# A change to a kernel

A Trainium2 kernel in raw Bass. Each change is traced through the code before it is run; then its result is given, and at the end why.

## The inputs

From the reference program:

~~~python
D_MODEL = 1024
BATCH = 1
SEQ = 512
DEPTH = 1
HEAD_DIM = 64
A_HEADS = 6
A_BRANCHES = ((128, 1), (512, 4), (2048, 16))
B_HEADS = 4
B_KEY_DIM = 32
B_VAL_DIM = 64
B_GATE_RANK = 16
B_GATE_TAU = 16.0
B_CHUNK = 16
C_HEADS = 6
C_BLOCK = 256
C_TOPK = 3
C_QCHUNK = 16
REL_BUCKETS = 32
REL_MAX_DIST = 2048
D_FF = 4 * D_MODEL
EPS = 1e-6
NEG_INF = -1e30
A_WIDTH = A_HEADS * HEAD_DIM
B_QK = B_HEADS * B_KEY_DIM
B_WIDTH = B_HEADS * B_VAL_DIM
C_WIDTH = C_HEADS * HEAD_DIM
MIX_WIDTH = A_WIDTH + B_WIDTH + C_WIDTH
IN_SIZES = (A_WIDTH, A_WIDTH, A_WIDTH, B_QK, B_QK, B_WIDTH, B_WIDTH, B_GATE_RANK, C_WIDTH, C_WIDTH, C_WIDTH)
IN_WIDTH = sum(IN_SIZES)
DEPTH_2 = 2
GRID_W = 64
CTX_LEN = 256
MLA_HEADS = 8
QK_NOPE = 64
QK_ROPE = 32
V_HEAD = 64
Q_LORA = 384
KV_LORA = 256
AXIS_ROPE = QK_ROPE // 2
ROPE_BASE = 10000.0
Q_BLOCK = 128
FNET_GROUPS = 4
FNET_GROUP_W = 64
FNET_W = FNET_GROUPS * FNET_GROUP_W
HYENA_W = 256
HYENA_CONV = 3
FILTER_EMB = 33
FILTER_ORDER = 64
OFF_Q = 0
def setup_inputs(seed=0):
    out = dict(first_inputs(seed))
    for name, value in second_inputs(seed + 1).items():
        if name != "x":
            out[name + "_2"] = value
    return out
def setup_inputs(seed=0):
    import zlib
    import numpy as np
    out = dict(_drawn_inputs(seed))
    spreads = {}
    factors = {'norm1_w': 3.53,
     'gla_b_a': 3.81,
     'gla_norm_w': 8.0,
     'norm2_w': 3.112,
     'final_norm_w': 2.7,
     'ctx_2': 4.752,
     'norm1_g_2': 3.416,
     'q_norm_g_2': 8.0,
     'kv_norm_g_2': 8.0,
     'hy_conv_b_2': 8.0,
     'hy_b1_2': 7.602,
     'hy_freq_2': 8.0,
     'hy_b2_2': 5.654,
     'norm2_g_2': 4.334}
    for name, (base, spread) in spreads.items():
        noise = np.random.default_rng([zlib.crc32(name.encode()), seed]).standard_normal(out[name].shape)
        drawn = base * np.exp(spread * noise) if base else spread * noise
        out[name] = __import__('jax').numpy.asarray(drawn.astype(out[name].dtype))
    for name, factor in factors.items():
        out[name] = (out[name] * factor).astype(out[name].dtype)
    return out
~~~

## The kernel

This version passes the check below. Parts that the changes do not touch are left out, as marked.

~~~python
import math
from contextlib import ExitStack
import numpy as np
import concourse.bass as bass
from concourse import mybir
F32 = mybir.dt.float32
F32R = mybir.dt.float32r
ALU = mybir.AluOpType
ACT = mybir.ActivationFunctionType
AX = mybir.AxisListType
P = 128
D = 1024
KT = D // P
S = 512
SC = 256
T2 = S + SC
# ... lines 17 to 19 left out
B_HEADS, B_DK, B_DV, B_RANK, B_CHUNK, B_TAU = 4, 32, 64, 16, 16, 16.0
# ... lines 21 to 25 left out
MH = 8
NOPE, ROPE = 64, 32
QL, KVL = 384, 256
HY = 256
SLOT = 1024
# ... lines 31 to 36 left out
STRIP = 640
# ... lines 38 to 43 left out
def shape_constants():
# ... lines 45 to 47 left out
    c["row"] = np.tile(np.arange(11) == 5, (P, 1)).astype(f64)
    two = (np.arange(P)[:, None] // 32 % 2) == (np.arange(P)[None, :] // 64)
# ... lines 50 to 52 left out
    c["not_first"] = np.tile((np.arange(S) % B_CHUNK != 0).astype(f64), (P, 1))
# ... lines 54 to 57 left out
    log_a = np.where((dist >= 0) & (times > 0), np.log(np.maximum(times, 1)), NEG)
    c["log_reach"] = np.zeros((P, STRIP))
    c["log_reach"][:A_HEADS] = log_a
    c["log_reach"][A_HEADS:A_HEADS + C_HEADS] = np.where(dist >= 0, 0.0, NEG)
    inv = (np.float32(10000.0) ** (-np.arange(0, 16, 2, dtype=np.float32) / 16)).astype(np.float32)
    tok = np.arange(S)
# ... lines 64 to 80 stand in the diff
def sequence_tables():
    out = {}
    for L, name in ((S, "x"), (SC, "c")):
        t = np.arange(L)
        by_parity = np.concatenate([t[0::2], t[1::2]])
# ... lines 86 to 101 left out
        ang = (np.float32(2.0 * math.pi) * t.astype(np.float32)[:, None] / np.float32(L) * fr).astype(np.float32)
        z = np.concatenate([pos, np.cos(ang), -np.sin(ang)], 1)
        lo, hi = math.log(1e-2) / 1.5, math.log(1e-2) / 0.3
# ... lines 105 to 113 left out
    flat, at = [], {}
    for k, rows in out.items():
        at[k] = (len(flat), len(rows), rows[0].shape[1])
# ... lines 117 to 122 left out
    plan, at = {}, 0
# ... lines 124 to 131 left out
class Ledger:
    def __init__(self, nc, stack, known):
        self.nc, self.stack, self.known = nc, stack, known
        self.sems, self.counts, self.at = {}, {}, {}
    def sem(self, name):
        if name not in self.sems:
            self.sems[name] = self.stack.enter_context(self.nc.semaphore(name))
        return self.sems[name]
    def did(self, name, key):
        assert (name, key) not in self.at, (name, key)
        self.counts[name] = self.counts.get(name, 0) + 1
        self.at[name, key] = self.counts[name]
        return self.sem(name), 1
    def when(self, name, key):
        return self.sem(name), (self.known[name, key] if self.known else 1)
class Dmas:
    def __init__(self, sem):
        self.sem, self.total = sem, 0
    def did(self):
        self.total += 16
        return self.sem, 16
def build(nc, dr, out_t, plan, known):
    with ExitStack() as top:
        led = Ledger(nc, top, known)
        did, when = led.did, led.when
        base = nc.sbuf_base + 31 & ~31
        free_at = [base]
        def keep(name, shape, dtype=F32):
            at = free_at[0]
            free_at[0] = at + (4 * int(np.prod(shape[1:])) + 31 & ~31)
            return nc.alloc_sbuf_tensor_at(name, shape, dtype, offset=at)
        ring = keep("weight_ring", [P, RING, SLOT])
        WS = keep("weight_split", [P, SPLIT_RING, 2, SLOT], F32R)
        squares_at = free_at[0]
# ... lines 166 to 172 stand in the diff
        gain_12 = keep("gain_of_both_norms", [P, KT])
        rs = keep("row_stats", [P, 1])
        small = {name: keep("s_" + name, [P, cols]) for name, cols in (
# ... lines 176 to 178 left out
        def place(name, shape, offset, dtype=F32):
            assert arena + offset + 4 * int(np.prod(shape[1:])) <= nc.sbuf_usable_end, name
            return nc.alloc_sbuf_tensor_at(name, shape, dtype, offset=arena + offset)
# ... lines 182 to 186 left out
        bucket_of = place("c_bucket_of", [P, STRIP], 70656)
        log_reach = place("c_log_reach", [P, STRIP], 73216)
# ... lines 189 to 210 left out
        LAT = place("latents", [P, 5, T2], 0)
        KR = place("k_rope", [P, T2], 15360)
# ... lines 213 to 220 left out
        IN = [place("spectrum_in_" + n, [P, S // P, 512], 43040 + 8192 * i) for i, n in enumerate(("cos", "sin"))]
        FE = place("fourier_even", [P, 512], 59424)
        FA = place("fourier_mid", [P, T2 // P, 512], 61472)
        VH = place("v_heads", [P, 2, MH * 2 * DH], 73760, F32R)
        OC = place("spectrum_odd", [P, 2, 512], 18464)
        PW = place("spectrum_tmp", [P, 512], 22560)
# ... lines 227 to 232 stand in the diff
        mla_st = place("mla_stat", [P, 3, 4], 70688)
        mla_lo = place("mla_low_part", [P, 2, 2 * P], 70752)
        HS_T2 = place("mix_split_2", [P, KT, 2, T2], 0, F32R)[:, :, :, :].rearrange("p k a c -> p a k c")
        G2 = place("hidden_2", [P, 2, 2 * GROUP, T2], 49152, F32R)
        act_tmp_2 = place("hidden_tmp_2", [P, 2, T2], 98304)
# ... lines 238 to 241 left out
        psum = top.enter_context(nc.psum_tensor("psum", [P, 8, 512], F32))
# ... lines 243 to 260 left out
            return x[:, 0:NCHUNK * w].rearrange("p (c w) -> p c w", w=w)
        bank_of = {}
# ... lines 263 to 269 stand in the diff
        late_sem = [led.sem(f"late_ring_{i}") for i in range(3)]
        late_cond_sem = led.sem("late_cond")
        mod_cond = led.sem("mod_cond")
        cond_in_sem, cond_saved_sem = led.sem("cond_in"), led.sem("cond_saved")
        rows_sem = led.sem("bias_rows_saved")
# ... lines 275 to 280 stand in the diff
        def lo_of(j):
            return "split_lo_pool" if j % 3 == 2 else "split_lo_vec"
        FINAL = 3 * P
        def sum_rows(nt, c):
            return FU[0:nt, 0, 0:P] if c == FINAL else SQ[0:nt, 1, c:c + P]
        LAST_APART = {"n1", "n2", "n3", "n3g", "l0n2", "l1n1", "l1n2", "fin"}
        def ring_of(i, a=0, z=SLOT, rows=P):
            return ring[0:rows, i % RING, a:z]
# ... lines 289 to 396 left out
        def streams_of(l):
            return [(0, S, "x")] if l else [(0, S, "x"), (S, T2, "c")]
        def tensor_program(pe):
# ... lines 400 to 414 left out
            def use_load(name, index, width=SLOT, split=False):
                i = len(loads)
                load_at[name, index] = i
                if split:
                    split_at[i] = len(split_use)
                    split_use[split_at[i]] = None
                loads.append((name, index, width, split))
                return i
# ... lines 423 to 844 left out
            def mid(l):
# ... lines 846 to 946 left out
                def back(lo, hi, nm):
                    L = hi - lo
# ... lines 949 to 983 left out
            def attention_2(l):
                tag, RG = f"mla{l}", ranges_of(l)
# ... lines 986 to 1005 stand in the diff
                    for r, (lo, hi) in enumerate(XB):
                        b = take(1, "turn")
# ... lines 1008 to 1016 left out
                def logits(n):
                    u, i = items[n]
                    h, q0, nq, k0, w = units[u]
# ... lines 1020 to 1026 left out
                    nb = 1 if w <= 512 else 2
                    b = take(2, "logits")
                    bank_of[tag, "logits", n] = b
# ... lines 1030 to 1042 stand in the diff
                        freed[b + r] = [(tag + "_act", ("exp", n))]
                def turned(n):
                    u, i = items[n]
# ... lines 1046 to 1055 left out
                def values(hv):
                    u, n0 = halves[hv]
                    h, _, _, k0, w = units[u]
# ... lines 1059 to 1069 left out
                def out_pair():
                    out, tiles = f"out2_{l}", [(m, ("w_out2", (l, m))) for m in range(2)]
                    bs = [take(2, "logits") for _ in tiles]
# ... lines 1073 to 1075 left out
                    yield from product_as_made(out, tiles, HS_T2, RG, lambda i: ((f"mix2_{l}_act", ("hi", i)), mix2_lo(l, i)),
                                               lambda m, r: (out + "_vec", ("add", m, r)), bs, at, MIX2)
# ... lines 1078 to 1099 left out
            def block_2(l):
                RG = ranges_of(l)
# ... lines 1102 to 1121 left out
        def vector_program(ve):
# ... lines 1123 to 1141 left out
                ve.tensor_tensor(buf[:, 0, a:z], buf[:, 0, a:z], tmp[:, a:z], ALU.add).then_inc(*did(tag + "_vec", ("sum", n)))
# ... lines 1143 to 1165 left out
                            ve.tensor_tensor(lo, tmp, hi.bitcast(F32), ALU.subtract).then_inc(*did(tag + "_vec", ("lo", t, r)))
# ... lines 1167 to 1174 left out
                        ve.scalar_tensor_tensor(out=x[:, a:z], in0=x[:, a:z], scalar=gain(t), in1=bank(bank_of[tag, "spread"] + r, z - a),
                                                op0=ALU.mult, op1=ALU.mult).then_inc(*did(tag + "_vec", ("scaled", t, r)))
# ... lines 1177 to 1254 left out
                    ve.tensor_tensor_scan(Bc[:, :], C["not_first"][:, :], la[:, :], 0.0, ALU.mult, ALU.add).then_inc(*did("gla_vec", "b"))
# ... lines 1256 to 1336 left out
                ve.scalar_tensor_tensor(out=att_p[i][:, :], in0=bank(bank_of["att", "logits", n], w), scalar=DH ** -0.5,
                                        in1=ST[:, u % 2, 384 - i * P:384 - i * P + w], op0=ALU.mult, op1=ALU.add).then_inc(*did("att_vec", ("bias", n)))
# ... lines 1339 to 1350 left out
                ve.tensor_copy(prob_columns(u, i), bank(bank_of["att", "turn", n], (i + 1) * P).rearrange("p (t q) -> p t q", q=P)).then_inc(*did("att_vec", ("probT", n)))
# ... lines 1352 to 1357 left out
                ve.tensor_copy(mix_1((5 if g else 0) + h // 2)[r0:r0 + DH], two(psum[r0:r0 + DH, bank_of["att", "values", u], :])).then_inc(*did("att_vec", ("mix", u)))
# ... lines 1359 to 1370 left out
                def keep(i):
                    if IN1.index(i) % 2:
                        ve.wait_ge(*when("gemm", ("in1", i)))
                        for name, key in in1_home_free(i):
                            ve.wait_ge(*when(name, key))
                        ve.tensor_copy(*in1_kept(i, bank_of["in1", i])).then_inc(*did("in1_vec", ("keep", i)))
# ... lines 1377 to 1445 left out
                                ve.tensor_tensor(x, ps, x, ALU.add).then_inc(*did(tag + "_vec", ("add", m, r)))
# ... lines 1447 to 1450 left out
            def mlp(tag, w1, w2, HS, G, act_tmp, ranges, gate, work, sums, gained=None):
                hi = ranges[-1][1]
                for g in range(NGROUP + 1):
# ... lines 1454 to 1465 left out
                    if g > 0:
                        for m in range(0, KT, 2):
                            stage(*w2(g - 1, m // 2))
                            for i in range(2):
                                for r, (a, z) in enumerate(ranges):
# ... lines 1471 to 1474 left out
                                    x, ps = X[:, m + i, a:z], psum[:, bank_of[tag, "down", g - 1, m + i] + r, 0:z - a]
                                    if gate is None:
                                        ve.tensor_tensor(x, ps, x, ALU.add).then_inc(*did(tag + "_vec", ("down", g - 1, m + i, r)))
# ... lines 1478 to 1494 left out
            def between_blocks():
                ve.wait_ge(*when("n3_pe", "sums"))
                ps = psum[:, bank_of["n3", "sums"], :]
# ... lines 1498 to 1520 left out
                        ve.tensor_scalar(d, ps, vec(bias_name, 0, 64), vec(f"ffr_{l}", 0, 64), ALU.add, ALU.mult).then_inc(*did(tag + "_vec", ("sine", which)))
                        magic = 1.5 * 2 ** 23
                        ve.wait_ge(*when(tag + "_vec", ("sine", which)))
                        ve.tensor_scalar(n_, d, 1.0 / (2 * math.pi), magic, ALU.mult, ALU.add).then_inc(*did(tag + "_vec", ("turns", which)))
                        ve.wait_ge(*when(tag + "_vec", ("turns", which)))
                        ve.tensor_scalar(n_, n_, magic, None, ALU.subtract).then_inc(*did(tag + "_vec", ("whole", which)))
# ... lines 1527 to 1533 left out
                            ve.scalar_tensor_tensor(out=d, in0=n_, scalar=-c, in1=d, op0=ALU.mult, op1=ALU.add).then_inc(*did(tag + "_vec", ("less", which, i)))
                        ve.wait_ge(*when(tag + "_vec", ("less", which, 2)))
                        ve.tensor_scalar(d, d, 3.1415925, -3.1415925, ALU.min, ALU.max).then_inc(*did(tag + "_vec", ("angle", which)))
# ... lines 1537 to 1565 left out
                                ve.tensor_tensor(fh1[:, :], fh1[:, :], fraw[:, j, :], ALU.add).then_inc(*did(tag + "_vec", ("abs", t)))
# ... lines 1567 to 1570 left out
            def in_projection_2(l):
                RG, streams = ranges_of(l), streams_of(l)
# ... lines 1573 to 1578 left out
                def conv(i, j):
                    for r, (a, z) in enumerate(RG):
                        ps = psum[:, bank_of[tag, i] + r, 0:z - a]
# ... lines 1582 to 1587 left out
                def make_z(i):
                    ve.wait_ge(*when(tag + "_vec", ("after", 4 + i, len(RG) - 1)))
                    ve.tensor_tensor(U[:, 2 + i, 0:hi_all], U[:, 2 + i, 0:hi_all], U[:, 4 + i, 0:hi_all], ALU.mult).then_inc(*did(tag + "_vec", ("z", i)))
                def rope_key(i):
                    a, z = XB[0]
                    ps = psum[:, bank_of[tag, i], 0:z - a]
# ... lines 1594 to 1603 stand in the diff
                        conv(i, j)
                        return
                    if kind == "rope":
                        rope_key(i)
                        return
                    dst = LAT if kind == "latent" else FU
                    for r, (a, z) in enumerate(in2_span(l, i)):
                        if (i + r) % 2:
                            ve.wait_ge(*when("gemm", (tag, i)))
                            ve.tensor_copy(dst[:, j, a:z], psum[:, bank_of[tag, i] + r, 0:z - a]).then_inc(*did(tag + "_vec", ("keep", i, r)))
# ... lines 1614 to 1646 left out
            def mid(l):
                tag, in2 = f"mid{l}", f"in2_{l}"
                streams = streams_of(l)
                def halves(t):
                    up = FA[:, t + (2 if t < 4 else 1), :]
                    ps = bank(bank_of[tag, "mid", t])
                    ve.wait_ge(*when(tag + "_act", ("mid", t + (2 if t < 4 else 1))))
                    ve.wait_ge(*when(tag + "_pe", ("mid", t)))
                    ve.tensor_tensor(FA[:, t, :], ps, up, ALU.add).then_inc(*did(tag + "_vec", ("plus", t)))
                    ve.wait_ge(*when(tag + "_vec", ("plus", t)))
                    ve.tensor_tensor(up, ps, up, ALU.subtract).then_inc(*did(tag + "_vec", ("less", t)))
# ... lines 1658 to 1681 left out
                        ve.tensor_copy(IN[1][:, t, 0:HY], IN[0][:, t, 0:HY]).then_inc(*did(tag + "_vec", ("z_in", nm, t)))
                def combine(nm, f, cs):
                    ps, odd, x = bank(bank_of[tag, "spectrum", nm, f][cs]), OC[:, cs, :], spectrum(nm, f, cs)
# ... lines 1685 to 1691 left out
                    ve.tensor_tensor(x[:, 0, :], ps, odd, ALU.add).then_inc(*did(tag + "_vec", ("plus_odd", nm, f, cs)))
                    a, b = (ps, odd) if cs == 0 else (odd, ps)
                    ve.tensor_tensor(x[:, 1, :], a, b, ALU.subtract).then_inc(*did(tag + "_vec", ("less_odd", nm, f, cs)))
# ... lines 1695 to 1703 left out
                        ve.tensor_tensor(rr, re[:, :, 0:HY], re[:, :, HY:512], ALU.mult).then_inc(*did(tag + "_vec", ("y_rr", nm, f)))
                        combine(nm, f, 1)
                        ve.wait_ge(*when(tag + "_vec", ("less_odd", nm, f, 1)))
                        ve.tensor_tensor(ii, im[:, :, 0:HY], im[:, :, HY:512], ALU.mult).then_inc(*did(tag + "_vec", ("y_ii", nm, f)))
                        ve.tensor_tensor(ri, re[:, :, 0:HY], im[:, :, HY:512], ALU.mult).then_inc(*did(tag + "_vec", ("y_ri", nm, f)))
                        ve.wait_ge(*when(tag + "_vec", ("y_ii", nm, f)))
                        ve.tensor_tensor(rr, rr, ii, ALU.subtract).then_inc(*did(tag + "_vec", ("y_real", nm, f)))
                        ve.tensor_tensor(ir, im[:, :, 0:HY], re[:, :, HY:512], ALU.mult).then_inc(*did(tag + "_vec", ("y_ir", nm, f)))
# ... lines 1712 to 1718 left out
                        ve.tensor_tensor(Y[:, 2 * f, 0, :], rr[:, 0, :], rr[:, 1, :], ALU.add).then_inc(*did(tag + "_vec", ("y_plus", nm, f)))
                        ve.tensor_tensor(Y[:, 2 * f + 1, 0, :], rr[:, 0, :], rr[:, 1, :], ALU.subtract).then_inc(*did(tag + "_vec", ("y_re", nm, f)))
                        ve.wait_ge(*when(tag + "_vec", ("y_ir", nm, f)))
                        ve.tensor_tensor(ri, ri, ir, ALU.add).then_inc(*did(tag + "_vec", ("y_imag", nm, f)))
                        ve.wait_ge(*when(tag + "_vec", ("y_imag", nm, f)))
                        ve.tensor_tensor(Y[:, 2 * f, 1, :], ri[:, 0, :], ri[:, 1, :], ALU.subtract).then_inc(*did(tag + "_vec", ("y_less", nm, f)))
                        ve.tensor_tensor(Y[:, 2 * f + 1, 1, :], ri[:, 0, :], ri[:, 1, :], ALU.add).then_inc(*did(tag + "_vec", ("y_im", nm, f)))
                def back(si, lo, hi, nm):
                    L = hi - lo
# ... lines 1728 to 1733 left out
                    for ct in range(2):
# ... lines 1735 to 1741 left out
                        ve.tensor_tensor(H2[:, 6 + ct, lo:hi], U[:, ct, lo:hi], z, ALU.mult).then_inc(*did(tag + "_vec", ("hyena", nm, ct)))
# ... lines 1743 to 1757 left out
            def attention_2(l):
                tag, RG = f"mla{l}", ranges_of(l)
                units, items, halves = mla_units(l), mla_items(l), mla_halves(l)
# ... lines 1761 to 1783 stand in the diff
                        if h > 2:
                            ve.wait_ge(*when(tag + "_pe", ("logits", last_logits[h - 3])))
                        ve.tensor_copy(KH[0:64, h % 3, lo:hi], psum[0:64, bank_of[tag, "k", p, r], 0:hi - lo]).then_inc(*did(tag + "_vec", ("k", p, r)))
                        yield
                def feed(n):
                    u, i = items[n]
                    h, k0 = units[u][0], units[u][3]
# ... lines 1791 to 1799 left out
                def exps(n):
                    w, nb = units[items[n][0]][4], 1 if units[items[n][0]][4] <= 512 else 2
                    ve.wait_ge(*when(tag + "_pe", ("logits", n)))
                    if n > 2:
                        ve.wait_ge(*when(tag + "_act", ("prob", n - 3)))
                    ve.tensor_reduce(mla_st[:, n % 3, 0:1], bank(bank_of[tag, "logits", n], w, nb), AX.X, ALU.max, negate=True).then_inc(*did(tag + "_vec", ("max", n)))
# ... lines 1806 to 1839 left out
            def block_2(l):
                RG = ranges_of(l)
# ... lines 1842 to 1863 left out
        def scalar_program(ac):
# ... lines 1865 to 1885 left out
            def root(tag, nt, n, factor=1):
                ac.wait_ge(*when(tag + "_pe", "sums"))
                ac.activation(sum_rows(nt, 0), psum[0:nt, bank_of[tag, "sums"], 0:P], ACT.Sqrt, bias=vec("eps", 0 if factor == 1 else 1, nt),
                              scale=factor / n).then_inc(*did(tag + "_act", ("root", 0)))
# ... lines 1890 to 1978 left out
            def mixers():
# ... lines 1980 to 2003 left out
                def keep(i):
                    if IN1.index(i) % 2 == 0:
                        ac.wait_ge(*when("gemm", ("in1", i)))
                        for name, key in in1_home_free(i):
                            ac.wait_ge(*when(name, key))
                        ac.copy(*in1_kept(i, bank_of["in1", i])).then_inc(*did("in1_act", ("keep", i)))
# ... lines 2010 to 2062 left out
                split_mix_1(KT - 1)
            def split_mix(l, i):
                att, t, hi = f"mla{l}", MIX2[i], ranges_of(l)[-1][1]
# ... lines 2066 to 2072 stand in the diff
                if i == 6:
                    ac.wait_ge(*when(att + "_pe", ("turned", n, mla_turns(l, n)[-1][0])))
                if t < 4:
                    hv = max(v for v, (u, _) in enumerate(mla_halves(l)) if mla_units(l)[u][0] <= 2 * t + 1)
                    ac.wait_ge(*when(att + "_vec", ("mix", hv)))
                ac.copy(mix2_part(0, i, hi), H2[:, t, 0:hi]).then_inc(*did(f"mix2_{l}_act", ("hi", i)))
# ... lines 2079 to 2143 left out
            def filters(l):
                yield
                for si, (lo, hi, nm) in enumerate(streams_of(l)):
# ... lines 2147 to 2152 left out
                    for t0 in range(0, nt, 2):
                        for t in (t0, t0 + 1):
# ... lines 2155 to 2158 left out
                            else:
                                ac.wait_ge(*when(tag + "_pool", ("minus", t)))
# ... lines 2161 to 2163 left out
            def in_projection_2(l):
                RG = ranges_of(l)
# ... lines 2166 to 2170 left out
                def evac(i):
                    _, kind, j = IN2[i]
                    for r, (a, z) in enumerate(in2_span(l, i)):
                        ps = psum[:, bank_of[tag, i] + r, 0:z - a]
                        if kind == "conv":
                            ac.wait_ge(*when("gemm", (tag, i)))
                            ac.activation(U[:, j, a:z], ps, ACT.Identity, bias=vecs[:, cb + j:cb + j + 1],
                                          scale=vecs[:, cw + 6 + j:cw + 7 + j]).then_inc(*did(tag + "_act", ("conv", j, r)))
# ... lines 2179 to 2185 stand in the diff
                            ac.copy(dst[:, j, a:z], ps).then_inc(*did(tag + "_act", ("keep", i, r)))
                for i in range(2):
# ... lines 2188 to 2192 left out
                for i in range(2, 14):
# ... lines 2194 to 2196 left out
                    if i == 7:
                        ac.wait_ge(*when(tag + "_vec", "rope_key"))
# ... lines 2199 to 2204 left out
                    if i == 10:
                        ac.wait_ge(*when(f"qn{l}_vec", ("scaled", 2, len(RG) - 1)))
# ... lines 2207 to 2214 left out
            def mid(l):
# ... lines 2216 to 2235 left out
                def put_in(lo, hi, nm):
                    if nm == "c":
                        ac.wait_ge(*when("table", bank_of[tag, "spectrum_load", "x", 1]))
                    for t in range((hi - lo) // P):
                        ac.wait_ge(*when(tag + "_pe", ("z", nm, t)))
                        ac.copy(IN[0][:, t, 0:HY], psum[:, bank_of[tag, "z", nm, t], 0:HY]).then_inc(*did(tag + "_act", ("z_in", nm, t)))
                def multiply_spectra(lo, hi, nm):
                    for f in range(half_tiles(nm)):
                        for cs in range(2):
# ... lines 2245 to 2248 left out
                            ac.copy(OC[:, cs, :], bank(b)).then_inc(*did(tag + "_act", ("odd", nm, f, cs)))
# ... lines 2250 to 2261 left out
            def attention_2(l):
                tag, RG = f"mla{l}", ranges_of(l)
                units, items, halves = mla_units(l), mla_items(l), mla_halves(l)
                last_logits = {}
                for n, (u, i) in enumerate(items):
# ... lines 2267 to 2284 stand in the diff
                        ac.wait_ge(*when(tag + "_vec", ("k", p, r)))
                        if h > 2:
                            ac.wait_ge(*when(tag + "_pe", ("logits", last_logits[h - 3])))
                        ac.copy(KH[0:64, h % 3, lo:hi], psum[64:128, bank_of[tag, "k", p, r], 0:hi - lo]).then_inc(*did(tag + "_act", ("k", p, r)))
                        yield
                def feed(n):
                    u, i = items[n]
                    h, k0 = units[u][0], units[u][3]
# ... lines 2293 to 2343 left out
            def block_2(l):
                RG = ranges_of(l)
# ... lines 2346 to 2362 left out
        def gpsimd_program(po):
# ... lines 2364 to 2518 left out
            def mid(l):
                tag, in2 = f"mid{l}", f"in2_{l}"
                streams = streams_of(l)
                def put_in(lo, hi, nm):
# ... lines 2523 to 2527 left out
                    for t in (nt - 2, nt - 1):
                        po.wait_ge(*filter_saved(l, nm, t))
# ... lines 2530 to 2535 stand in the diff
                po.tensor_tensor(FA[:, 0, :], FA[:, 0, :], FA[:, 1, :], ALU.subtract).then_inc(*did(tag + "_pool", ("even", 1)))
                if l == 0:
                    put_in(*streams[1])
            def attention_2(l):
                tag, RG = f"mla{l}", ranges_of(l)
                units, items = mla_units(l), mla_items(l)
                last_logits = {}
# ... lines 2543 to 2553 stand in the diff
                for m in range(KT):
                    stage("w_out1", m)
                normed_split("n2", HS_T1, X1, None)
                mlp("mlp1", lambda f: ("w_ff1", f), lambda g, m: ("w_ff2", (g, m)), act_tmp_1, X1)
            def block_2(l):
# ... lines 2559 to 2564 stand in the diff
                split_mix(l)
                for m in range(KT):
                    stage("w_out2", (l, m))
                normed_split(tag, HS_T2, RG, 1)
                mlp(f"mlp2_{l}", lambda f: ("w_mlp1", (l, f)), lambda g, m: ("w_mlp2", (l, g, m)), act_tmp_2, RG)
# ... lines 2570 to 2572 left out
        def sync_program(sy):
            at = [0]
            def fill(upto):
                while at[0] <= upto and at[0] < len(loads):
# ... lines 2577 to 2579 left out
                    if i >= RING:
# ... lines 2581 to 2583 left out
                        else:
                            sy.wait_ge(*when(*done_with.get(i - RING, ("table", i - RING))))
                    src = dr[name][index % 1000] if name == "tables" else dr[name][index[0]] if name == "w_uv" else dr[name][index]
                    sy.dma_start(ring_of(i, 0, w), src if w == SLOT else src[:, 0:w]).then_inc(ring_sem[i % RING], 16)
# ... lines 2588 to 2651 left out
def tiles(w, cols):
    return slots_of(w[:, cols])
def lay_out(a):
# ... lines 2655 to 2660 left out
    AQ, AK, AV, BQ, BK, BV, BR, BA, CQ, CK, CV, _ = np.cumsum([0, 384, 384, 384, 128, 128, 256, 256, 16, 384, 384, 384])
# ... lines 2662 to 2673 left out
    swap = np.where(j % 16 < 8, j + 8, j - 8)
    w2 = a["w_in_2"]
    off_kr, off_f = QL + KVL, QL + KVL + ROPE
    st = [P * i for i in range(5)] + [off_f + P * i for i in range(8)]
    pad = np.zeros((D, 64), np.float32)
# ... lines 2679 to 2687 stand in the diff
    d["w_uk"] = np.stack([np.stack([tiles(ukv[l], nope(p)) for p in range(4)]) for l in range(2)])
    d["w_uv"] = np.stack([tiles(ukv[l], vals) for l in range(2)])
    d["w_out2"] = np.stack([np.stack([tiles(a["w_out_2"][l], c) for c in cols(KT)]) for l in range(2)])
    d["w_mlp1"] = np.stack([np.stack([tiles(a["w_mlp1_2"][l], c) for c in cols(FT)]) for l in range(2)])
    d["w_mlp2"] = np.stack([ff2(a["w_mlp2_2"][l]) for l in range(2)])
# ... lines 2693 to 2718 left out
def kernel(**inputs):
# ... lines 2720 to 2722 left out
    def blank():
        nc = bacc.Bacc("TRN2", target_bir_lowering=False, num_devices=1)
        dr = {n: nc.dram_tensor("in_" + n, a.shape, F32, kind="ExternalInput").ap() for n, a in arrays.items()}
        return nc, dr, nc.dram_tensor("out_t", (P, KT, S), F32, kind="ExternalOutput").ap()
    counted = build(*blank(), at, None)
    nc, dr, out_t = blank()
# ... lines 2729 to 2732 left out
~~~

## The check

Each version is built for the chip and then run in the instruction-level simulator with its race detector on. The run must end, and the outputs must be finite and agree with the reference within bounds. A version can fail by a data race, a semaphore race, a deadlock, NaN or inf, wrong values, a read of memory that it has not written, or a refusal by the build. The simulator fills memory that was never written with NaN and refuses most reads of bytes that still belong to an earlier tile.

## Change 1, to the kernel above

~~~diff
--- before.py
+++ after.py
@@ -64,17 +64,18 @@
     ang = np.concatenate([(tok // 64).astype(np.float32)[:, None] * inv, (tok % 64).astype(np.float32)[:, None] * inv], 1)
     j = np.arange(ROPE)
     which = j // 16 * 8 + j % 8
-    c["rope"] = np.zeros((P, S))
-    c["rope"][64:96] = np.cos(ang)[:, which].T
-    c["rope"][96:128] = (np.sin(ang)[:, which] * np.where(j % 16 < 8, -1.0, 1.0)).T
+    c["rope"] = np.tile(np.cos(ang)[:, which].T, (P // ROPE, 1))
+    c["rope_sin"] = np.tile(np.sin(ang)[:, which].T, (P // ROPE, 1))
+    first_half = np.where(np.arange(P) % 16 < 8, 1.0, -1.0)
+    c["sign"] = np.stack([-first_half, first_half], 1)
     g = np.arange(P)
     same = g[:, None] // 64 == g[None, :] // 64
     a = 2 * np.pi * ((g[:, None] % 64) * (g[None, :] % 64) % 64) / 64
     c["dft64"] = np.concatenate([np.cos(a) * same, np.sin(a) * same], 1)
     return {k: v.astype(np.float32) for k, v in c.items()}
-CONSTS = ["ident", "row", "spread", "mean64", "in_chunk", "not_first", "bucket_of", "log_reach", "rope", "dft64"]
+CONSTS = ["ident", "row", "spread", "mean64", "in_chunk", "not_first", "bucket_of", "log_reach", "rope", "rope_sin", "sign", "dft64"]
 CONST_W = {"ident": P, "row": 11, "spread": P, "mean64": P, "in_chunk": P // B_CHUNK, "not_first": S,
-           "bucket_of": STRIP, "log_reach": STRIP, "rope": S, "dft64": 2 * P}
+           "bucket_of": STRIP, "log_reach": STRIP, "rope": S, "rope_sin": S, "sign": 2, "dft64": 2 * P}
 def slots_of(table):
     k, m = table.shape
     return np.ascontiguousarray(table.reshape(k // P, P, m).transpose(1, 0, 2).reshape(P, -1))
@@ -166,7 +167,7 @@
         SQ = keep("squares", [P, 2, T2])
         SQF = keep("shifted", [P, T2])
         X = keep("residual", [P, KT, T2])
-        C = {n: keep("c_" + n, [P, CONST_W[n]]) for n in CONSTS if n not in ("bucket_of", "log_reach")}
+        C = {n: keep("c_" + n, [P, CONST_W[n]]) for n in CONSTS if n not in ("bucket_of", "log_reach", "rope_sin")}
         vecs = keep("vecs", [P, VECS])
         MOD = keep("modulation", [P, 2, 2, 48])
         GS = keep("gain_scale", [P, 2, 2, 2, KT])
@@ -227,6 +228,9 @@
         SP = place("spectrum", [P, 6, 512], 86240)
         Y = place("spectrum_product", [P, S // P, 2, HY], 61472)
         QH = place("q_heads", [P, 3, T2], 18464)
+        q_sin = place("rope_sin", [P, S], 81952)
+        k_sin = SQF[:, 0:S]
+        q_turn = SQ[:, 0, :]
         KH = place("k_heads", [P, 3, T2], 27680)
         mla_p = place("mla_prob", [P, 3, T2], 36896)
         mla_pt = place("mla_probT", [P, 2, 2, T2 // P, 2 * P], 46112, F32R)
@@ -263,7 +267,7 @@
         loads, load_at, split_at, split_use, done_with, next_split = [], {}, {}, {}, {}, {}
         inputs_first, inputs_rest, inputs_strips = (Dmas(led.sem("inputs_" + n)) for n in ("first", "rest", "strips"))
         inputs_context = Dmas(led.sem("inputs_context"))
-        FIRST, REST, THREE = 3 * 16, (5 + 6) * 16, 2 * 16
+        FIRST, REST, THREE = 3 * 16, (5 + 7) * 16, 2 * 16
         x_sem = [led.sem(f"x_{i}") for i in range(4)]
         ring_sem = [led.sem(f"ring_{i}") for i in range(RING)]
         mod_sem = [led.sem(f"mod_ring_{i}") for i in range(4)]
@@ -275,6 +279,7 @@
         strip_sem = [led.sem("strip_load_0"), led.sem("strip_load_1")]
         filter_sem = [led.sem("filter_saved_0"), led.sem("filter_saved_1")]
         filter_load_sem = led.sem("filter_load")
+        k_sin_sem, q_sin_sem = led.sem("k_sin_loaded"), led.sem("q_sin_loaded")
         stored_sem = led.sem("stored")
         def landed(i):
             return ring_sem[i % RING], 16 * (i // RING + 1)
@@ -986,20 +991,20 @@
                 units, items, halves = mla_units(l), mla_items(l), mla_halves(l)
                 pe.wait_ge(*when(f"mid{l}_vec", ("v", 5)))
                 def make_pair(p):
-                    i = use_load("w_uq", (l, p), 2 * 3 * P)
+                    i = use_load("w_uq", (l, p), (1 if p % 2 else 2) * 3 * P)
                     pe.wait_ge(*landed(i))
-                    for h in (2 * p, 2 * p + 1):
+                    for what in ("q",) if p % 2 else ("rope", "q"):
                         for r, (lo, hi) in enumerate(RG):
                             b = take(1, "turn")
-                            bank_of[tag, "q", h, r] = b
+                            bank_of[tag, what, p, r] = b
                             wait_bank(b)
+                            at = 3 if what == "rope" else 0
                             for k in range(3):
-                                m = pe.matmul(psum[:, b, 0:hi - lo], ring_of(i, ((h % 2) * 3 + k) * P, ((h % 2) * 3 + k + 1) * P),
-                                              LAT[:, k, lo:hi], start=k == 0, stop=k == 2)
-                            m.then_inc(*did(tag + "_pe", ("q", h, r)))
-                            freed[b] = [(tag + "_act", ("q", h, r))]
-                            if (h, r) == (2 * p + 1, len(RG) - 1):
-                                done_with[i] = (tag + "_pe", ("q", h, r))
+                                m = pe.matmul(psum[:, b, 0:hi - lo], ring_of(i, (at + k) * P, (at + k + 1) * P), LAT[:, k, lo:hi], start=k == 0, stop=k == 2)
+                            m.then_inc(*did(tag + "_pe", (what, p, r)))
+                            freed[b] = [(tag + "_vec", ("rope", p, r)) if what == "rope" else (tag + "_act", ("q", 2 * p + 1, r))]
+                            if what == "q" and r == len(RG) - 1:
+                                done_with[i] = (tag + "_pe", ("q", p, r))
                             yield
                     i = use_load("w_uk", (l, p), 2 * P)
                     pe.wait_ge(*landed(i))
@@ -1030,13 +1035,17 @@
                     wait_bank(*range(b, b + nb))
                     if i == 0:
                         pe.wait_ge(*when(tag + "_act", ("q", h, len(RG) - 1)))
+                        pe.wait_ge(*when(tag + "_vec", ("q_rope", h)))
                         pe.wait_ge(*when(tag + "_act", ("k", h // 2, 1)))
                         pe.wait_ge(*when(tag + "_vec", ("k", h // 2, 1)))
-                        pe.wait_ge(*when(tag + "_pool", ("k_rope", h)))
+                        if h < 3:
+                            pe.wait_ge(*when(tag + "_pool", ("k_rope", h)))
+                        if k0 == S:
+                            pe.wait_ge(*when(tag + "_pool", ("q_context", h)))
                     q = q0 + P * i
                     for off in range(0, w, 512):
                         pw = min(512, w - off)
-                        m = pe.matmul(psum[:, b + off // 512, 0:pw], QH[0:96, h % 3, q:q + P], KH[0:96, h % 3, k0 + off:k0 + off + pw],
+                        m = pe.matmul(psum[:, b + off // 512, 0:pw], QH[:, h % 3, q:q + P], KH[:, h % 3, k0 + off:k0 + off + pw],
                                       start=True, stop=True)
                     m.then_inc(*did(tag + "_pe", ("logits", n)))
                     for r in range(nb):
@@ -1594,10 +1603,16 @@
                     ve.wait_ge(*when("gemm", (tag, i)))
                     ve.wait_ge(inputs_rest.sem, REST)
                     ve.wait_ge(*when(("n3" if l == 0 else "l1n1") + "_pool", ("lo", 7, 1)))
-                    ve.tensor_tensor(SQ[64:96, 0, 0:S], ps[64:96], C["rope"][64:96, :], ALU.mult).then_inc(*did(tag + "_vec", "rope_cos"))
-                    ve.tensor_tensor(SQ[64:96, 1, 0:S], ps[96:128], C["rope"][96:128, :], ALU.mult).then_inc(*did(tag + "_vec", "rope"))
+                    cos, minus, plus = C["rope"], C["sign"][96:128, 0:1], C["sign"][96:128, 1:2]
+                    ve.tensor_tensor(SQ[64:96, 0, 0:S], ps[64:96], cos[64:96, :], ALU.mult).then_inc(*did(tag + "_vec", "rope_cos"))
+                    ve.scalar_tensor_tensor(out=SQ[96:128, 1, 0:S], in0=ps[96:128], scalar=plus, in1=cos[96:128, :], op0=ALU.mult,
+                                            op1=ALU.mult).then_inc(*did(tag + "_vec", "rope_swapped_cos"))
+                    ve.wait_ge(k_sin_sem, 16 * (l + 1))
+                    ve.tensor_tensor(SQ[96:128, 0, 0:S], ps[64:96], k_sin[64:96, :], ALU.mult).then_inc(*did(tag + "_vec", "rope_sin"))
+                    ve.scalar_tensor_tensor(out=SQ[64:96, 1, 0:S], in0=ps[96:128], scalar=minus, in1=k_sin[96:128, :], op0=ALU.mult,
+                                            op1=ALU.mult).then_inc(*did(tag + "_vec", "rope"))
                     ve.wait_ge(*when(tag + "_vec", "rope"))
-                    ve.tensor_tensor(KR[64:96, a:z], SQ[64:96, 0, 0:S], SQ[64:96, 1, 0:S], ALU.add).then_inc(*did(tag + "_vec", "rope_key"))
+                    ve.tensor_tensor(KR[64:128, a:z], SQ[64:128, 0, 0:S], SQ[64:128, 1, 0:S], ALU.add).then_inc(*did(tag + "_vec", "rope_key"))
                 def evac(i):
                     _, kind, j = IN2[i]
                     if kind == "conv":
@@ -1761,23 +1776,33 @@
                 last_logits = {}
                 for n, (u, i) in enumerate(items):
                     last_logits[units[u][0]] = n
+                def turn_query(h):
+                    p, m = h // 4 * 2, 32 * (h % 4)
+                    x = q_turn[m:m + 32, 0:S]
+                    ve.wait_ge(*when(tag + "_vec", ("rope", p, 0)))
+                    if h > 2:
+                        ve.wait_ge(*when(tag + "_pe", ("logits", last_logits[h - 3])))
+                    ve.tensor_tensor(QH[64:96, h % 3, 0:S], x, C["rope"][m:m + 32, :], ALU.mult).then_inc(*did(tag + "_vec", ("q_cos", h)))
+                    if h == 0:
+                        ve.wait_ge(q_sin_sem, 16 * (l + 1))
+                    ve.tensor_tensor(QH[96:128, h % 3, 0:S], x, q_sin[m:m + 32, :], ALU.mult).then_inc(*did(tag + "_vec", ("q_rope", h)))
                 def make_pair(p):
-                    for h in (2 * p, 2 * p + 1):
+                    if p % 2 == 0:
                         for r, (lo, hi) in enumerate(RG):
-                            if r == 0:
-                                b = bank_of[tag, "q", h, 0]
-                                ve.wait_ge(*when(tag + "_pe", ("q", h, 0)))
-                                if h == 0:
-                                    ve.wait_ge(*when(f"mid{l}_vec", ("hyena", streams_of(l)[-1][2], 1)))
-                                else:
-                                    ve.wait_ge(*when(tag + "_vec", ("q_rope", h - 1)))
-                                if h > 2:
-                                    ve.wait_ge(*when(tag + "_pe", ("logits", last_logits[h - 3])))
-                                ve.tensor_tensor(SQ[64:96, 0, 0:S], psum[64:96, b, 0:S], C["rope"][64:96, :], ALU.mult).then_inc(*did(tag + "_vec", ("q_cos", h)))
-                                ve.tensor_tensor(SQ[64:96, 1, 0:S], psum[96:128, b, 0:S], C["rope"][96:128, :], ALU.mult).then_inc(*did(tag + "_vec", ("q_sin", h)))
-                                ve.wait_ge(*when(tag + "_vec", ("q_sin", h)))
-                                ve.tensor_tensor(QH[64:96, h % 3, 0:S], SQ[64:96, 0, 0:S], SQ[64:96, 1, 0:S], ALU.add).then_inc(*did(tag + "_vec", ("q_rope", h)))
+                            ve.wait_ge(*when(tag + "_pe", ("rope", p, r)))
+                            if p == 0 and r == 0:
+                                ve.wait_ge(*when(f"mid{l}_vec", ("hyena", streams_of(l)[-1][2], 1)))
+                            if p and r == 0:
+                                ve.wait_ge(*when(tag + "_vec", ("q_rope", 2 * p - 1)))
+                            if p and r == 1:
+                                ve.wait_ge(*when(tag + "_pool", ("q_context", 2 * p - 1)))
+                            ve.tensor_copy(q_turn[:, lo:hi], psum[:, bank_of[tag, "rope", p, r], 0:hi - lo]).then_inc(*did(tag + "_vec", ("rope", p, r)))
                             yield
+                    turn_query(2 * p)
+                    yield
+                    turn_query(2 * p + 1)
+                    if l == 0:
+                        yield
                     for r, (lo, hi) in enumerate(XB):
                         h = 2 * p
                         ve.wait_ge(*when(tag + "_pe", ("k", p, r)))
@@ -2066,7 +2091,7 @@
                 n = len(mla_items(l)) - 1
                 if i == 0:
                     ac.wait_ge(*when(att + "_pe", ("k", MH // 2 - 1, 1)))
-                    ac.wait_ge(*when(att + "_pool", ("k_rope", MH - 1)))
+                    ac.wait_ge(*when(att + "_pool", ("k_rope", 2)))
                     ac.wait_ge(*when(f"mid{l}_act", ("fourier", streams_of(l)[-1][2], 0)))
                 if i == 3:
                     ac.wait_ge(*when(att + "_pe", ("logits", n)))
@@ -2179,7 +2204,8 @@
                         elif kind == "rope":
                             if r == 1:
                                 ac.wait_ge(*when("gemm", (tag, i)))
-                                ac.copy(KR[64:96, a:z], ps[64:96]).then_inc(*did(tag + "_act", ("keep", i, r)))
+                                ac.copy(KR[64:96, a:z], ps[64:96]).then_inc(*did(tag + "_act", ("plain", i)))
+                                ac.activation(KR[96:128, a:z], ps[96:128], ACT.Identity, scale=C["sign"][96:128, 1:2]).then_inc(*did(tag + "_act", ("keep", i, r)))
                         elif (i + r) % 2 == 0:
                             dst = LAT if kind == "latent" else FU
                             ac.wait_ge(*when("gemm", (tag, i)))
@@ -2267,18 +2293,17 @@
                     last_logits[units[u][0]] = n
                 ac.wait_ge(*when(f"mid{l}_vec", ("hyena", streams_of(l)[-1][2], 1)))
                 def make_pair(p):
-                    for h in (2 * p, 2 * p + 1):
-                        for r, (lo, hi) in enumerate(RG):
-                            b = bank_of[tag, "q", h, r]
-                            ac.wait_ge(*when(tag + "_pe", ("q", h, r)))
+                    if p % 2 == 0:
+                        for _ in RG:
+                            yield
+                    for r, (lo, hi) in enumerate(RG):
+                        ac.wait_ge(*when(tag + "_pe", ("q", p, r)))
+                        for h in (2 * p, 2 * p + 1):
                             if h > 2:
                                 ac.wait_ge(*when(tag + "_pe", ("logits", last_logits[h - 3])))
-                            if r == 0:
-                                ac.wait_ge(*when(tag + "_vec", ("q_sin", h)))
-                                ac.copy(QH[0:64, h % 3, 0:S], psum[0:64, b, 0:S]).then_inc(*did(tag + "_act", ("q", h, r)))
-                            else:
-                                ac.copy(QH[0:96, h % 3, lo:hi], psum[0:96, b, 0:hi - lo]).then_inc(*did(tag + "_act", ("q", h, r)))
-                            yield
+                            half = psum[64 * (h % 2):64 * (h % 2) + 64, bank_of[tag, "q", p, r], 0:hi - lo]
+                            ac.copy(QH[0:64, h % 3, lo:hi], half).then_inc(*did(tag + "_act", ("q", h, r)))
+                        yield
                     for r, (lo, hi) in enumerate(XB):
                         h = 2 * p + 1
                         ac.wait_ge(*when(tag + "_pe", ("k", p, r)))
@@ -2530,6 +2555,7 @@
                     for c in range(2):
                         po.dma_start(IN[c][:, 0:nt, HY:512], FILTERS[l][nm][:, :, c, :]).then_inc(filter_load_sem, 16)
                 put_in(*streams[0])
+                po.dma_start(q_sin[:, :], dr["c_rope_sin"]).then_inc(q_sin_sem, 16)
                 po.wait_ge(*when(tag + "_vec", ("plus", 1)))
                 po.tensor_tensor(FE[:, :], FA[:, 0, :], FA[:, 1, :], ALU.add).then_inc(*did(tag + "_pool", ("even", 0)))
                 po.wait_ge(*when(tag + "_pool", ("even", 0)))
@@ -2543,11 +2569,19 @@
                 for n, (u, i) in enumerate(items):
                     last_logits[units[u][0]] = n
                 po.wait_ge(*when(f"mid{l}_vec", ("hyena", streams_of(l)[-1][2], 1)))
-                for h in range(MH):
-                    if h > 2:
-                        po.wait_ge(*when(tag + "_pe", ("logits", last_logits[h - 3])))
-                    po.tensor_copy(KH[64:96, h % 3, :], KR[64:96, :]).then_inc(*did(tag + "_pool", ("k_rope", h)))
-                po.wait_ge(*when(tag + "_pool", ("k_rope", MH - 1)))
+                for h in range(3):
+                    po.tensor_copy(KH[64:128, h, :], KR[64:128, :]).then_inc(*did(tag + "_pool", ("k_rope", h)))
+                    if l == 0:
+                        po.memset(QH[96:128, h, S:T2], 0.0).then_inc(*did(tag + "_pool", ("no_turn", h)))
+                if l == 0:
+                    po.wait_ge(*when(tag + "_pool", ("no_turn", 2)))
+                    for h in range(MH):
+                        m = 32 * (h % 4)
+                        po.wait_ge(*when(tag + "_vec", ("rope", h // 4 * 2, 1)))
+                        if h > 2:
+                            po.wait_ge(*when(tag + "_pe", ("logits", last_logits[h - 3])))
+                        po.tensor_copy(QH[64:96, h % 3, S:T2], q_turn[m:m + 32, S:T2]).then_inc(*did(tag + "_pool", ("q_context", h)))
+                po.wait_ge(*when(tag + "_pool", ("q_context", MH - 1) if l == 0 else ("k_rope", 2)))
                 split_lo(load_at["w_out2", (l, 0)] + 1)
             def block_1():
                 mixers()
@@ -2559,6 +2593,8 @@
                 RG = ranges_of(l)
                 tag = f"l{l}n2"
                 normed_split("n3" if l == 0 else "l1n1", HS_2, XB, 1)
+                po.wait_ge(*when(("n3" if l == 0 else "l1n1") + "_pool", ("lo", KT - 1, 1)))
+                po.dma_start(k_sin[64:128, :], dr["c_rope_sin"][64:128, :]).then_inc(k_sin_sem, 16)
                 in_projection_2(l)
                 mid(l)
                 attention_2(l)
@@ -2679,9 +2715,9 @@
     kr = [slots_of(np.concatenate([pad, w2[l][:, off_kr + j], w2[l][:, off_kr + swap]], 1)) for l in range(2)]
     d["w_in2"] = np.stack([np.stack([tiles(w2[l], slice(s, s + P)) for s in st] + [kr[l]]) for l in range(2)])
     uq = a["w_uq_2"]
-    head = lambda h: np.concatenate([96 * h + np.arange(64), 96 * h + 64 + j, 96 * h + 64 + swap])
-    d["w_uq"] = np.stack([np.stack([np.concatenate([tiles(uq[l], head(2 * p)), tiles(uq[l], head(2 * p + 1))], 1)
-                                    for p in range(4)]) for l in range(2)])
+    two_heads = lambda p: np.concatenate([96 * h + np.arange(64) for h in (2 * p, 2 * p + 1)])
+    turns = lambda p: np.concatenate([96 * h + 64 + j for h in range(p // 2 * 4, p // 2 * 4 + 4)])
+    d["w_uq"] = np.stack([np.stack([np.concatenate([tiles(uq[l], two_heads(p)), tiles(uq[l], turns(p))], 1) for p in range(4)]) for l in range(2)])
     ukv = a["w_ukv_2"]
     nope = lambda p: np.concatenate([128 * (2 * p + i) + np.arange(64) for i in range(2)])
     vals = np.concatenate([128 * h + 64 + np.arange(64) for h in range(MH)])
~~~

### Trace

1. The hunks, in order.
- Constants: `rope` becomes cos on 128 rows; `rope_sin` and `sign` [P,2] are new.
- `C` gains `sign`, not `rope_sin`.
- New names: `q_sin` at 81952, `k_sin = SQF[:, 0:S]`, `q_turn = SQ[:, 0, :]`.
- `REST` grows by 16; semaphores `k_sin_sem`, `q_sin_sem`.
- PE `make_pair`: banks "rope" (even p only) and "q" per pair.
- PE `logits`: 128 rows; waits `q_rope`, `k_rope` (h<3), `q_context`.
- Vector `rope_key`: writes `KR[64:128]` through SQ.
- Vector `turn_query` and the `q_turn` copy.
- Scalar `split_mix`: waits `k_rope` 2.
- Scalar `evac`: context `KR[96:128]`.
- Scalar `make_pair`: two halves of one bank.
- Pool: `q_sin` DMA; three KH copies, three memsets, eight `q_context` copies; `k_sin` DMA.
- Host: `w_uq` laid out anew.

2. Is the arithmetic the same? With s = −1 on the first half of each 16, the rotated query is q·cos + s·swap(q)·sin. Since `which` is equal for j and swap(j), the dot product equals Σ q_j cos_j k'_j + Σ q_j sin_j · plus_j · k'_swap(j), where plus = −s.
- Rows 64:96 need k' = k·cos + minus·swap(k)·sin: `rope_cos` plus `rope`, with `minus = -first_half`.
- Rows 96:128 need plus·swap(k)·cos + k·sin, as plus² = 1: `rope_swapped_cos` plus `rope_sin`.
- Context keys are unrotated: rows 96:128 need plus·swap(k), which `scale=C["sign"][96:128, 1:2]` gives.
- Context queries get plain q in 64:96 and the memset zero in 96:128.
All four cases match.

3. Weight layout. `two_heads(p)` has 128 columns, tiled to 3·P slot columns; `turns(p)` follows at 3P..6P, and `at = 3` for "rope". For p=0,1 the turns are heads 0..3, for p=2,3 heads 4..7; `turn_query` uses `h // 4 * 2` and m = 32·(h%4): h=5 gives p=2, m=32, the second head of that group. Odd p loads 384 columns and reads 0..384. `done_with[i]` is the last "q" matmul, issued after the "rope" ones, and the Trainium skill (TensorE: Matmul & The Clock Gate) states matmuls finish in program order. The slot is released correctly.

4. `REST`. `C` grows from 8 to 9 entries, and the count from 11 to 12 transfers. The load loop is left out; the printed counts agree.

5. Operand legality. In `rope_key` each instruction has one PSUM input; the SBUF input and pointer scalar start together (`plus` and `cos` at 96, `minus` and `k_sin` at 96). The final add reads both SQ halves from 64. In `turn_query`, `x`, `rope` and `q_sin` all start at m. Pool touches SBUF only. All starts are 0, 32, 64 or 96.

6. First writes. `k_sin[64:128]` is loaded, and reads are 64:96 and 96:128, behind `wait_ge(k_sin_sem, 16 * (l + 1))`: 16, then 32. `SQ[64:128, 0]` is filled by `rope_cos` and `rope_sin`, `SQ[64:128, 1]` by `rope` and `rope_swapped_cos`; the wait on "rope", the last of the four, precedes the add. `KH[64:128, 0..2]` is written once per layer, and the printed k copies write only `KH[0:64]`, so heads 3..7 reuse it; PE has already waited `k_rope` 0, 1, 2. `QH[96:128, :, S:T2]` is zeroed before `q_context` 0 through the wait on `no_turn` 2. Nothing printed reads unwritten bytes.

7. Where does `q_sin` lie? VH spans 73760 + 2·8·2·64·4 = 81952 (DH = 64); `q_sin` ends at 84000; SP starts at 86240. HS_T2 ends at 49152. G2 (from 49152) covers these bytes, but it is written in the MLP, after the output sum that depends on `q_rope` 7, and read before the next layer's norm. Placements at lines 213–220 and the waits of `put_in` are left out. The read is behind `wait_ge(q_sin_sem, 16 * (l + 1))` at h=0; one DMA per layer, so the count cannot be met early.

8. Does the `k_sin` DMA overwrite SQF while the norm reads it? Pool first waits for its own `("lo", KT - 1, 1)`, the last split of that norm, then issues. Which engine reads SQF in `normed_split` is left out. The printed order is closed by that wait.

9. `q_turn` reuse, l=0.
- p=0, r=0: waits PE `("rope",0,0)` and `hyena`, writes columns 0:512; r=1 writes 512:768.
- Heads 0..3 read 0:512 behind `("rope", 0, 0)`; pool reads 512:768 behind `("rope", 0, 1)`.
- p=2, r=0 waits `q_rope` 3; r=1 waits `q_context` 3. Both are the last readers of their columns.
- l=1 has r=0 only, so `q_context` is never asked for on vector.
Write-after-read is covered on both ranges.

10. QH slots. Head 3 takes slot 0, head 7 slot 1. Vector, scalar and pool each wait `last_logits[h - 3]` before writing, on disjoint rows or columns: scalar 0:64, vector 64:128 × 0:512, pool 64:96 × 512:768. PE waits scalar `("q", h, last r)`, `q_rope` h (which follows `q_cos` on the same counter) and, for `k0 == S`, `q_context` h.

11. PSUM. A "rope" bank is read by vector only and freed on `("rope", p, r)`; a "q" bank by scalar only, freed on `("q", 2p+1, r)`, its second copy. The removed `q_sin` wait kept two engines off one bank; that sharing is gone. In the input projection the key `("keep", i, r)` moves to the later scalar instruction, and "rope" stays the last vector reader of its bank.

12. Yields before the k steps. l=0: PE 4 (even p), 2 (odd); scalar 2+2, 2; vector 2+1+1, 1+1. l=1: PE 2, 1; scalar 2, 1; vector 1+1, 1. The three engines agree.

13. A cycle? Scalar now waits `last_logits[2p − 2]` at the first q step instead of a later one. The body of `feed`, which fixes when steps are drawn, is left out. Among printed waits: `q_context` 3 needs `last_logits[0]` and `("rope",0,1)`, both earlier than pair 2; `q_context` 7 needs `last_logits[4]`, the same point at which the old `k_rope` 7 held pool before `split_lo`. No printed cycle forms.

14. `split_mix` overwrites LAT and KR (15360..18432). KR's last reader is now `k_rope` 2, the key waited on; LAT's last reader is the k matmul of pair 3, issued after its q matmuls. The old key 7 no longer exists and has no other printed user.

15. Weighing. Values, first writes, bank ownership, semaphore counts and step counts all close on printed lines. The riskiest new access is the DMA into `k_sin`, closed by `po.wait_ge(... ("lo", KT - 1, 1))` on the write side and `ve.wait_ge(k_sin_sem, 16 * (l + 1))` on the read side; next come the `q_sin` bytes and the earlier scalar wait, which touch left-out lines. No fault follows from the printed code, so the version is expected to pass.

Verdict before the run: it passes the check (chance of passing: 62 in 100).

### Result

The version failed with a data race.

~~~text
RaceCondition: Serialization hazard (Pool instruction with Q7 core 2 writing SBUF partitions 96-111 then Pool instruction with Q7 core 0 writing SBUF partitions 96-111): the earlier instruction is Pool instruction #178 and engine Pool is only synchronized with Pool instructions through #175 when the current instruction issues; two Q7 cores both reading, or both writing, the same 16 SBUF partitions at the same time can corrupt data and hang the Pool engine (seen on trn2 hardware). Make the Pool engine wait for the earlier instruction's completion before it issues the current one.
Earlier instruction:
I-21373 :  PL TensorCopy wait:S[mid0_vec]>=74 out=[dt.float32@k_heads_132_set+147456:[[2304, 64], [1, 768]]] in=[dt.float32@k_rope_110_set+49152:[[768, 64], [1, 768]]]  update:S[mla0_pool]++1
Current instruction:
I-21374 :  PL Memset out=[dt.float32@q_heads_130_set+221696:[[2304, 32], [1, 256]]] mode=Const constant=0  update:S[mla0_pool]++1
~~~

## Trying a fix

Pool instruction #178 is the copy `po.tensor_copy(KH[64:128, h, :], KR[64:128, :])` for h = 0. Its operands start at partition 64, so Q7 core 2 writes partitions 96-111. The next instruction in the loop, `po.memset(QH[96:128, h, S:T2], 0.0)`, starts at 96, so core 0 writes 96-111. Pool is synchronized only through #175 there, and separate bytes do not help. The added memset set the fault off, and its interleaving repeats it: the copies for h = 1 and h = 2 follow a memset, and each has a memset after it. A repair has to complete one kind before the other starts. Keeping the three copies together, waiting for `("k_rope", 2)`, then issuing the three memsets needs one wait. The `q_context` copies already wait for `("no_turn", 2)` and use cores 0 and 1 on both sides.

~~~diff
--- before.py
+++ after.py
@@ -2572,7 +2572,8 @@
                 for h in range(3):
                     po.tensor_copy(KH[64:128, h, :], KR[64:128, :]).then_inc(*did(tag + "_pool", ("k_rope", h)))
-                    if l == 0:
+                if l == 0:
+                    po.wait_ge(*when(tag + "_pool", ("k_rope", 2)))
+                    for h in range(3):
                         po.memset(QH[96:128, h, S:T2], 0.0).then_inc(*did(tag + "_pool", ("no_turn", h)))
-                if l == 0:
                     po.wait_ge(*when(tag + "_pool", ("no_turn", 2)))
                     for h in range(MH):
~~~

The three copies use the same core per partition group, and so do the three memsets; the wait separates the two sets. The `q_context` reads at m = 0, 32, 64 and 96 always start on core 0, and their writes stay at 64-95. The wait names an earlier Pool instruction, so it adds no cycle, and the counts renumber by key. The first error may have hidden others: the left-out users of SQF and of the `q_sin` bytes, and the earlier scalar waits, remain the risk. Chance of passing: 66 in 100.

The patched version passed the check.

The run confirms that the reported pair was the fault and that no second one stood behind it in the simulator; the patched version was not run on a chip. The patch cures it with one completion wait at `l == 0`. It gives up any overlap of the three memsets with the copies. A memset over `QH[64:128, h, S:T2]` would start where the copies start and likely need no wait between them (not run). So the sentence "A repair has to complete one kind before the other starts" is too strict: operands that start at the same partition keep each 16-partition group on one core.

## Why change 1 failed

Two Q7 cores must not both write, or both read, the same 16 partitions at once, even at different bytes. The rule comes from the message, and its core numbers count from the start partition of the operand. The Trainium skill (GPSIMD Engine Reference) agrees that consecutive Pool instructions are no barrier between cores. Before the change every `k_rope` copy used `[64:96]`, so each partition kept one core. The hazard is real on trn2.

The trace in hindsight. Step 5 dismissed the Pool hunk with "Pool touches SBUF only. All starts are 0, 32, 64 or 96", checking each start for legality and never comparing the starts of neighbours. Step 6 ordered the memset only against its follower ("zeroed before `q_context` 0 through the wait on `no_turn` 2"), and step 10 listed the QH writers without it. No step visited the copy and the memset as a pair. The unchecked assumption was that back-to-back Pool instructions on disjoint bytes need no ordering.

The printed loop showed the alternation with no `wait_ge` in it, where the old loop used one partition range throughout. Step 15 ranked the DMA into `k_sin` as the riskiest new access, then the `q_sin` bytes and the earlier scalar wait. The patched version leaves all three as they were and passes. Its sentence "No fault follows from the printed code" is false: the copy, the memset and the missing wait are all printed. The counts in steps 4, 7, 12 and 14 hold.

To carry over. When a change lets a Pool compute instruction issue before an earlier one with a different operand start partition is known to be complete, whether or not the two are neighbours, check whether both write (or both read) a common 16-partition group, even in different tensors, and look for a wait on the earlier one's completion semaphore between them.
